# A change to a kernel

A Trainium2 kernel in raw Bass. Each change is traced through the code before it is run; then its result is given, and at the end why.

## The inputs

From the reference program:

~~~python
D_MODEL = 1024
BATCH = 1
SEQ = 256
DEPTH = 2
N_BRANCH = 4
A_HEADS = 4
A_HEAD_DIM = 128
A_WIDTH = A_HEADS * A_HEAD_DIM
IDX_HEADS = 4
IDX_DIM = 64
TOPK_MAX = 256
CB_WIDTH = 512
CB_CONV = 31
CC_WIDTH = 512
CC_CONV = 3
SB_HEADS = 4
SB_HEAD_DIM = 128
SB_WIDTH = SB_HEADS * SB_HEAD_DIM
D_FF = 2816
FFN_CONV = 3
ROPE_THETA = 500000.0
ROT_FRACTION_DIV = 4
BLOCK_Q = 128
NORM_EPS = 1e-6
SPLIT_SIZES = (A_WIDTH, A_WIDTH, A_WIDTH, IDX_HEADS * IDX_DIM, IDX_DIM, IDX_HEADS,
               2 * CB_WIDTH, 3 * CC_WIDTH, 3 * SB_WIDTH, N_BRANCH * D_MODEL)
N_IN = sum(SPLIT_SIZES)
RMS_EPS = 1e-6
Q_BLOCK = 128
MLA_HEADS = 4
MLA_NOPE = 64
MLA_ROPE = 32
MLA_V = 64
MLA_Q_LORA = 256
MLA_KV_LORA = 128
MLA_WIDTH = MLA_HEADS * MLA_V
ROPE_THETA_2 = 10000.0
GDN_HEADS = 4
GDN_DK = 128
GDN_DV = 128
GDN_CONV = 4
GDN_CHUNK = 64
GDN_WIDTH = GDN_HEADS * GDN_DV
MOBA_HEADS = 4
MOBA_DH = 64
MOBA_BLOCK = 256
MOBA_TOPK = 3
MOBA_WIDTH = MOBA_HEADS * MOBA_DH
T5_BUCKETS = 32
def setup_inputs(seed=0):
    out = dict(first_inputs(seed))
    for name, value in second_inputs(seed + 1).items():
        if name != "x":
            out[name + "_2"] = value
    return out
def setup_inputs(seed=0):
    import zlib
    import numpy as np
    out = dict(_drawn_inputs(seed))
    spreads = {}
    factors = {'g_qa': 6.894,
     'g_ka': 6.419,
     'cb_ln_b': 5.441,
     'norm_w_2': 8.0,
     'mla_q_norm_2': 8.0,
     'mla_w_uq_2': 2.901,
     'mla_kv_norm_2': 8.0,
     'gdn_norm_w_2': 8.0,
     't5_table_2': 4.911,
     'final_norm_w_2': 2.782}
    for name, (base, spread) in spreads.items():
        noise = np.random.default_rng([zlib.crc32(name.encode()), seed]).standard_normal(out[name].shape)
        drawn = base * np.exp(spread * noise) if base else spread * noise
        out[name] = __import__('jax').numpy.asarray(drawn.astype(out[name].dtype))
    for name, factor in factors.items():
        out[name] = (out[name] * factor).astype(out[name].dtype)
    return out
~~~

## The kernel

This version passes the check below. Parts that the changes do not touch are left out, as marked.

~~~python
from contextlib import ExitStack
import numpy as np
import concourse.bass as bass
from concourse import mybir
F32 = mybir.dt.float32
I32 = mybir.dt.int32
ALU = mybir.AluOpType
ACT = mybir.ActivationFunctionType
AX = mybir.AxisListType
P = 128
S = 256
D = 1024
L = 2
FF = 2816
NIN1 = 10052
NIN2 = 3752
SLOT = 4 * 512
NSLOT = 3
PART = 2 * 512
NPART = 4
F32R = mybir.dt.float32r
NEG = -1e30
PICKED = -3e38
PL = {}
# ... lines 25 to 30 left out
NPL = _at
ROWS = {"g_q": (0, 128), "g_k": (128, 128), "g_ki": (256, 64)}
CN = {}
# ... lines 34 to 40 left out
NCN = _at
# ... lines 42 to 44 left out
    def __init__(self, sem):
        self.sem, self.n, self.ops, self.seen = sem, 0, [], {}
    def wait(self, *tokens):
        for t in tokens:
            if t is None:
                continue
            if isinstance(t, list):
                self.wait(*t)
            elif self.seen.get(id(t[0]), 0) < t[1]:
                self.seen[id(t[0])] = t[1]
                self.ops.append(lambda e, t=t: e.wait_ge(t[0], t[1]))
    def quiet(self, fn):
        self.ops.append(fn)
    def __call__(self, fn, *after):
        self.wait(*after)
        self.n += 1
        self.ops.append(lambda e: fn(e).then_inc(self.sem, 1))
        return (self.sem, self.n)
    def run(self, e):
        for op in self.ops:
            op(e)
def build(nc, a, out):
    ctx = ExitStack()
    with ctx:
        def sb(name, shape, dt=F32):
            return ctx.enter_context(nc.sbuf_tensor(name, shape, dt))
        def sem(name):
            return ctx.enter_context(nc.semaphore(name))
        banks = [ctx.enter_context(nc.psum_tensor(f"bank{i}", [P, 512], F32)) for i in range(8)]
# ... lines 74 to 93 left out
        fhi = first.enter_context(nc.sbuf_tensor("fhi", [P, 2, 4, S], F32R))
        flo = first.enter_context(nc.sbuf_tensor("flo", [P, 2, 4, S], F32R))
        w1 = first.enter_context(nc.sbuf_tensor("w1", [P, 18568], F32))
        first.close()
        w2 = sb("w2", [P, 24064])
        def part1(o, n):
            assert o + n <= 18568
            return w1[:, o:o + n]
        def c4(ap):
            return ap.rearrange("p (c s) -> p c s", s=S)
# ... lines 104 to 120 left out
        def part2(o, n):
            return w2[:, o:o + n]
# ... lines 123 to 133 left out
        pe, ve, ac, po = (Queue(sem(n)) for n in ("s_pe", "s_dve", "s_act", "s_pool"))
# ... lines 135 to 139 left out
        def con(name, a0=0, a1=None):
            o, w = CN[name]
            return cst[:, o + a0:o + (w if a1 is None else a1)]
        def prm(name, layer, a0=0, a1=None):
            o, w = PL[name]
            o += layer * NPL
            return par[:, o + a0:o + (w if a1 is None else a1)]
        def row(name, layer):
            o, w = ROWS[name]
            return gains[:, layer * 320 + o:layer * 320 + o + w]
        def dma(q, dst, src, s, *after):
            q.wait(*after)
            q.quiet(lambda e: e.dma_start(dst, src).then_inc(s, 16))
        ident = con("ident")
        loads, parts = [], []
        def load(src, cuts):
            k, n = src.shape[1], src.shape[2]
            assert k * n <= SLOT
            for c in cuts:
                parts.append((len(loads),) + c)
            loads.append((src, k, n))
        def load_k8(w, c0, c1):
            for k in (0, 4):
                load(w[:, k:k + 4, c0:c1], [(0, 2, 0, c1 - c0), (2, 4, 0, c1 - c0)])
# ... lines 164 to 181 left out
                def down(i):
                    for k in range(4 * i, min(4 * i + 4, 22), 2):
                        load(w[:, k:k + 2, :], [(0, 2, 0, 512), (0, 2, 512, 1024)])
# ... lines 185 to 208 left out
        def issue(i, *after):
            if i < len(loads):
                src, k, n = loads[i]
                dma(sp, ring[:, i % NSLOT, 0:k * n].rearrange("p (k n) -> p k n", k=k), src,
                    s_slot[i % NSLOT], *after)
# ... lines 214 to 226 left out
        def take():
            j = used[0]
            used[0] += 1
            while cutq[0] <= min(j + NPART - 1, len(parts) - 1) and cutq[0] - NPART < j:
                split_part(cutq[0])
                cutq[0] += 1
            return (j,) + landed.pop(j)
        def done(j, th, tl):
            hi_done[j], lo_done[j] = th, tl
            while cutq[0] <= min(j + NPART, len(parts) - 1):
                split_part(cutq[0])
                cutq[0] += 1
        free = [None] * 8
        turn = {"m": 0, "s": 0}
        def bank(kind):
            b = turn[kind] % 4 + (4 if kind == "s" else 0)
            turn[kind] += 1
            return b, banks[b], free[b]
        def group(o, pairs, *after, start=True, stop=True, tr=False):
            pe.wait(*after)
            tok = None
            for i, (l_, r_) in enumerate(pairs):
                last = i == len(pairs) - 1
                f = (lambda e, l_=l_, r_=r_, i=i, last=last:
                     e.matmul(o, l_, r_, start=start and i == 0, stop=stop and last))
                if last:
                    tok = pe(f)
                else:
                    pe.quiet(f)
            return tok
        def turnover(o, i_, *after):
            k = i_.shape[0]
            return pe(lambda e: e.transpose(o, i_, ident[0:k, 0:k]), *after)
        def vtt(o, i0, i1, op, *after, q=None):
            return (q or ve)(lambda e: e.tensor_tensor(o, i0, i1, op), *after)
        def vts(o, i0, s1, s2, o1, o2, *after, q=None):
            if s2 is None:
                return (q or ve)(lambda e: e.tensor_scalar(o, i0, s1, None, o1), *after)
            return (q or ve)(lambda e: e.tensor_scalar(o, i0, s1, s2, o1, o2), *after)
        def vst(o, i0, s_, i1, o1, o2, *after, q=None):
            return (q or ve)(lambda e: e.scalar_tensor_tensor(out=o, in0=i0, scalar=s_, in1=i1, op0=o1, op1=o2), *after)
        def vcp(o, i_, *after, q=None):
            return (q or ve)(lambda e: e.tensor_copy(o, i_), *after)
        def act(o, i_, f, *after, **kw):
            return ac(lambda e: e.activation(o, i_, f, **kw), *after)
        def half(n):
            return mhalf[:, :].to_broadcast([P, n])
        def bc(ap, shape, ax=1):
            return ap.unsqueeze(ax).to_broadcast(shape)
        def split(h_, l_, src, *after):
            th = act(h_, src, ACT.Copy, *after)
            return [th, vtt(l_, src, h_, ALU.subtract, th)]
        def streamed(nparts, src, t_src, chans=None, toks=None, held=None, k0=0, first_=True, final=True,
                     on=None):
            sh, sl = src
            nb = 2 if toks else (chans + 1) // 2
            if held is None:
                held = [bank("m") for _ in range(nb)]
            for q_ in range(nparts):
                j, wh, wl, th, tl = take()
                kn = wh.shape[1]
                if q_ == 0:
                    pe.wait([h_[2] for h_ in held])
                pe.wait([t_src[c] for c in range(k0 // 2, (k0 + kn + 1) // 2)] if isinstance(t_src, Pairs)
                        else t_src)
                ends = []
                for half_, tok in ((0, th), (1, tl)):
                    pe.wait(tok)
                    w_ = (wh, wl)[half_]
                    todo = []
                    for u in range(2 if toks else chans):
                        for k in range(kn):
                            for s_ in ((sh, sl) if half_ == 0 else (sh,)):
                                if toks:
                                    o = held[u][1][:, 0:toks]
                                    pr = (s_[:, k0 + k, u * P:u * P + P], w_[:, k, 0:toks])
                                    opens = k == 0 and s_ is sh
                                else:
                                    o = held[u // 2][1][:, (u % 2) * S:(u % 2) * S + S]
                                    pr = (w_[:, k, u * P:u * P + P], s_[:, k0 + k, :])
                                    opens = k == 0 and s_ is sh and u % 2 == 0
                                todo.append((o, pr, first_ and q_ == 0 and half_ == 0 and opens,
                                             final and q_ == nparts - 1 and half_ == 1))
                    for n_, (o, pr, st_, sp_) in enumerate(todo):
                        f = (lambda e, o=o, pr=pr, st_=st_, sp_=sp_:
                             e.matmul(o, pr[0], pr[1], start=st_, stop=sp_, skip_group_check=True))
                        if n_ == len(todo) - 1:
                            ends.append(pe(f))
                        else:
                            pe.quiet(f)
                done(j, ends[0], ends[1])
                k0 += kn
                if on:
                    on()
            return held, ends[1]
        assert CN["ident"] == (0, 128)
        dma(sp, x[:, :, :], a["x"][0].rearrange("(t p) d -> p t d", p=P), s_x)
# ... lines 324 to 333 left out
        GAIN = (s_gn, 16)
        CST, PAR, XIN, IDN = (s_c, 16), (s_p, 16), (s_x, 16), (s_id, 16)
# ... lines 336 to 338 left out
        z2 = ve(lambda e: e.memset(ccp[:, :, 0:2], 0.0))
        def normed_T(layer, gname, t_x):
            ts = []
            for tb, nh in ((0, 0), (1, 0), (0, 1), (1, 1)):
                cols = slice(512 * nh, 512 * nh + 512)
                q_ = 2 * tb + nh
                ts.append(act(xn[:, tb, cols], x[:, tb, cols], ACT.Square, t_x[q_], scale=1.0 / 32,
                              accum_out=st[:, q_:q_ + 1]))
            t = vst(st[:, 4:6], st[:, 0:4:2], 1e-6, st[:, 1:4:2], ALU.add, ALU.add, ts)
# ... lines 348 to 370 left out
        def rope(v, nh, half, cos, sin, tmp, t):
            x1, x2 = v[:, :, 0:half], v[:, :, half:2 * half]
            c, s_ = bc(cos, [P, nh, half]), bc(sin, [P, nh, half])
            ts = [vtt(tmp[:, 0], x1, c, ALU.mult, t), vtt(tmp[:, 1], x2, s_, ALU.mult, t),
                  vtt(tmp[:, 2], x2, c, ALU.mult, t), vtt(tmp[:, 3], x1, s_, ALU.mult, t)]
            vtt(x1, tmp[:, 0], tmp[:, 1], ALU.subtract, ts)
            return vtt(x2, tmp[:, 2], tmp[:, 3], ALU.add, ts)
# ... lines 378 to 423 left out
                t = outp(tb, bk, lambda h, kb: (V(h, kb), pt[tb][kb][:, h, :]), tb + 1,
                         [tp[tb], t_v, fr])
                war_pt[tb] = t[0]
                free[b] = t[1]
            yield
        beside = []
        def tick(sides):
            ahead, rest = sides
            for g in list(beside):
                try:
                    next(g)
                except StopIteration:
                    beside.remove(g)
            again = 1 if ahead else 2
            if ahead:
                try:
                    next(ahead[0])
                except StopIteration:
                    ahead.pop(0)
            for _ in range(again):
                if rest:
                    g = rest.pop(0)
                    try:
                        next(g)
                        rest.append(g)
                    except StopIteration:
                        pass
        def drain(sides):
            while sides[0] or sides[1] or beside:
                tick(sides)
        def tables(res):
            t = vcp(posf[:, :], posi[:, :], (s_pos, 16))
# ... lines 456 to 459 left out
            MAGIC = 12582912.0
            TWO = [6.28125, 0.0019350051879882812, 3.019916050561733e-07, 2.0561020951390433e-14]
# ... lines 462 to 489 left out
        def block1(l, t_x):
            t_h = normed_T(l, "g_mix", t_x)
            res = {}
            sides = ([], [])
            hh = (hhi, hlo)
            qk = [A1.rearrange("p (h d) -> p h d", h=8), B1.rearrange("p (h d) -> p h d", h=8)]
            vA = vAf.rearrange("p (t n) -> p t n", t=2)
# ... lines 497 to 501 left out
            F = [(fhi[:, r], flo[:, r]) for r in range(2)]
            def go():
                tick(sides)
            if l == 0:
                sides[0].append(tables(at_start))
            held, t = streamed(4, hh, t_h, chans=4, on=go)
            for p_, (b, bk, _) in enumerate(held):
                tsg = act(sgb[:, 2 * p_:2 * p_ + 2].rearrange("p c s -> p (c s)"), bk[:, :], ACT.Sigmoid, t,
                          res.get("sgb"))
                free[b] = tsg
            held, t = streamed(4, hh, t_h, chans=4, on=go)
            tg = []
            for p_, (b, bk, _) in enumerate(held):
# ... lines 515 to 522 left out
                def add_tap(j, t):
                    last[3] = vtt(cacc[:, 3], cacc[:, 3], tap[:, j % 2], ALU.add, t, last[3], q=po)
                    taps[j % 2] = last[3]
# ... lines 526 to 688 left out
                def outp(tb, bk, pr, nkb, aft):
                    for h in range(4):
                        t = group(bk[:, h * P:h * P + P], [pr(h, kb) for kb in range(nkb)], aft)
                    e_ = split(F[1][0][:, :, tb * P:tb * P + P], F[1][1][:, :, tb * P:tb * P + P],
                               bk[:, :].rearrange("p (h k) -> p h k", h=4), t, res["wo_c"])
                    res["ya", tb] = e_
                    return t, e_
# ... lines 696 to 795 left out
            def short_branch():
                for j in range(3):
                    for c in range(4):
                        wv = prm("cc_w", l, c * 3 + j, c * 3 + j + 1)
                        if j == 0:
                            t = vts(yc[:, c], ccp[:, c, 0:S], wv, None, ALU.mult, None, tc_, PAR, z2)
                        else:
                            t = vst(yc[:, c], ccp[:, c, j:j + S], wv, yc[:, c], ALU.mult, ALU.add, t)
                    yield
                t = vtt(yc, yc, gbS, ALU.mult, t, tb_)
                res["yc"] = split(F[1][0], F[1][1], yc, t)
                yield
            sides[1].append(short_branch())
            mprev = [None] * 4
            for n_b, (bi, key, r) in enumerate(((1, "yb", 0), (2, "yc", 1), (3, "yd", 0), (0, "ya", 1))):
                for hf in range(2):
# ... lines 812 to 828 left out
                    for p_, (b, bk, _) in enumerate(held):
# ... lines 830 to 833 left out
                        if n_b == 0:
                            while ("mask", 1) not in res:
                                tick(sides)
                            mprev[q_] = free[b] = res["sgb"] = vtt(m2, b3, g2, ALU.mult, t, tsg, res["mask", 1])
                        else:
                            free[b] = vtt(g2, b3, g2, ALU.mult, t, tsg)
                            mprev[q_] = res["sgb"] = vtt(m2, m2, g2, ALU.add, free[b], mprev[q_],
                                                         q=ve if n_b == 3 else po)
                        if n_b == 3 and hf == 1:
                            mprev[q_] = split(hhi[:, 2 * q_:2 * q_ + 2], hlo[:, 2 * q_:2 * q_ + 2], m2,
                                              mprev[q_], t_gate)
                res["wo_" + "abcd"[bi]] = t
            drain(sides)
            t_x = row_out((hhi, hlo), mprev, t_x)
            t_h = normed_T(l, "g_ffn", t_x)
            z3 = ve(lambda e: e.memset(gpad[:, :, :, 0:2], 0.0), t_x)
            acc = [bank("s") for _ in range(4)]
            fre = [None, None]
# ... lines 852 to 856 left out
            def down(i6, kn, tf):
                t_nh = [None, None]
                for k in range(0, kn, 2):
                    for nh in range(2):
                        _, t_nh[nh] = streamed(1, F[i6 % 2], tf, toks=512, held=[acc[nh], acc[2 + nh]], k0=k,
                                         first_=i6 == 0 and k == 0, final=i6 == 5 and k == kn - 2)
                        if i6 == 5 and k == kn - 2:
                            add_half(acc, nh, t_nh[nh], t_xo)
                fre[i6 % 2] = t_nh[1]
                return t_nh
            for i6 in range(6):
                n = 4 if i6 < 5 else 2
                held, t = streamed(4, hh, t_h, chans=n)
                ty = [None] * 4
                for p_, (b, bk, _) in enumerate(held):
# ... lines 872 to 883 left out
                    lastg[p_] = ty[2 * p_ + 1]
                held, t = streamed(4, hh, t_h, chans=n)
                t1 = act(sg[:, 0:n], y[:, 0:n], ACT.Sigmoid, ty[0:n])
                t1 = vtt(y[:, 0:n], y[:, 0:n], sg[:, 0:n], ALU.mult, t1)
# ... lines 888 to 899 left out
            return t_xo
        def add_half(acc, nh, t, t_xo):
            for tb in range(2):
                b, bk = acc[2 * tb + nh][0:2]
                xs = x[:, tb, nh * 512:nh * 512 + 512]
                free[b] = t_xo[2 * tb + nh] = vtt(xs, bk[:, :], xs, ALU.add, t)
        def row_out(src, t_src, t_x, order=(0, 1, 2, 3), before=None, on=None):
            acc = [bank("m") for _ in range(4)]
            t_xo = [None] * 4
            for n, c in enumerate(order):
                if before:
                    before(c)
                calm[0] = n > 1
                for nh in range(2):
                    _, t = streamed(1, src, t_src[c], toks=512, held=[acc[nh], acc[2 + nh]], k0=2 * c,
                                    first_=n == 0, final=n == 3, on=on)
                    if n == 3:
                        add_half(acc, nh, t, t_xo)
            calm[0] = False
            return t_xo
        def bias_tiles():
            yield
            for h in range(4):
                b, bk, fr = bank("s")
                t = group(bk[:, 0:S], [(bufB[:, 0:128], bufA[:, h * S:(h + 1) * S])], (s_bi, 64), (s_fl, 16), fr)
                t = vcp(bia[:, h, :], bk[:, 0:S], t)
                free[b] = t
                t_bias[0] = vtt(bia[:, h, 128:256], bia[:, h, 128:256], con("causal"), ALU.add, t)
                yield
        t_bias = [None]
        def block2(l, t_x):
            z4 = ve(lambda e: e.memset(gdp[:, :, :, 0:3], 0.0), t_x)
            dma(ac, wuq[:, :, :], a["mla_w_uq_2"][l].rearrange("(k p) n -> p k n", p=P), s_u, t_x)
            dma(ac, wukv[:, :], a["mla_w_ukv_2"][l], s_u)
            t_wu = (s_u, 32 * (l + 1))
            t_h = normed_T(l, "norm2", t_x)
            res = {}
            sides = ([], [])
            if l == 0:
                for h in range(4):
                    dma(ac, bufA[:, h * S:(h + 1) * S], a["toep"][h], s_bi, (s_sc, 16), t_x)
                dma(ac, bufB[:, 0:128], a["flip"], s_fl)
                sides[1].append(bias_tiles())
            yT = mer
            m0 = xn[:, :, 0:416]
            mtmp = xn[:, :, 416:1024]
            hh = (hhi, hlo)
            def go():
                tick(sides)
            qm = [bufA[:, 0:384].rearrange("p (h d) -> p h d", h=4), bufB[:, 0:384].rearrange("p (h d) -> p h d", h=4)]
            km = [bufA[:, 384:768].rearrange("p (h d) -> p h d", h=4), bufB[:, 384:768].rearrange("p (h d) -> p h d", h=4)]
            vm = [bufA[:, 768:1024], bufB[:, 768:1024]]
            lgs = [bufC[:, :], bufD[:, :]]
            cqT = bufE[:, 0:512].rearrange("p (k s) -> p k s", k=2)
            ckT = bufE[:, 512:768]
            qmT = bufF[:, :].rearrange("p (h s) -> p h s", s=S)
# ... lines 956 to 1021 left out
                def mask(tb, hp):
                    return bc(mk0 if tb == 0 else mk1, [P, 2, P * (tb + 1)])
# ... lines 1024 to 1032 left out
                def mqT(h, tb):
                    return cq[64 * (h % 2):64 * (h % 2) + 64, h // 2, tb * P:tb * P + P]
                def mkT(h, k0, k1):
                    return ck[64 * (h % 2):64 * (h % 2) + 64, h // 2, k0:k1]
                def mask2(tb, hp):
                    return bia[:, hp:hp + 3:2, 128:256] if tb == 0 else bia[:, hp:hp + 3:2, :]
# ... lines 1039 to 1044 left out
            def pair_out(name, c0, gname):
                def outp(tb, bk, pr, nkb, aft):
                    for h in range(4):
                        o = bk[64 * (h % 2):64 * (h % 2) + 64, (h // 2) * P:(h // 2) * P + P]
                        t = group(o, [pr(h, kb) for kb in range(nkb)], aft)
                    e_ = act(yT[:, c0:c0 + 2, tb * P:tb * P + P],
                             bk[:, 0:2 * P].rearrange("p (h k) -> p h k", h=2), ACT.Copy, t)
                    res[name, tb] = e_
                    return t, e_
                return outp
# ... lines 1055 to 1060 left out
            def cell(n):
                o = nst[0]
                nst[0] += n
                return st[:, o:o + n]
# ... lines 1065 to 1081 left out
            def decay_prep(t_rows):
                b, bk, fr = bank("s")
                for tb in range(2):
                    t = turnover(bk[:, 8 * tb:8 * tb + 8], rows8[:, tb * P:tb * P + P], t_rows, fr)
                free[b] = tbg = vcp(bg, bk[:, 0:16].rearrange("p (t n) -> p t n", t=2), t)
                t = act(beta, bg[:, :, 0:4], ACT.Sigmoid, tbg)
                ta = vtt(t4a, bg[:, :, 4:8], bc(prm("dtb", l), [P, 2, 4]), ALU.add, tbg)
                t1 = act(t4b, t4a, ACT.Abs, ta)
                t1 = act(t4b, t4b, ACT.Exp, t1, scale=-1.0)
                t1 = act(t4b, t4b, ACT.Ln, t1, bias=1.0)
                t2 = act(ea, prm("alog", l), ACT.Exp)
                t1 = vst(t4a, t4a, 0.0, t4b, ALU.max, ALU.add, t1, t2)
                t1 = vst(gv, t4a, -1.0, bc(ea, [P, 2, 4]), ALU.mult, ALU.mult, t1, t)
                for _ in range(3):
                    yield
                b, bk, fr = bank("s")
                for tb in range(2):
                    t = group(bk[:, 16 * tb:16 * tb + 4], [(con("tri"), gv[:, tb])], t1, fr)
                    t = group(bk[:, 16 * tb + 4:16 * tb + 8], [(con("blk"), gv[:, tb])])
                    t = group(bk[:, 16 * tb + 8:16 * tb + 12], [(con("half0"), gv[:, tb])])
                    t = group(bk[:, 16 * tb + 12:16 * tb + 16], [(con("half1"), gv[:, tb])])
                v = bk[:, 0:32].rearrange("p (t n) -> p t n", t=2)
                t2 = vcp(gc, v[:, :, 0:4], t)
                t3 = vts(ngc, v[:, :, 0:4], -1.0, None, ALU.mult, None, t)
                t4 = vtt(edl, v[:, :, 4:8], gc, ALU.subtract, t2)
                t5 = act(gend.rearrange("p t c h -> p t (c h)"), v[:, :, 8:16], ACT.Exp, t3, t4)
                t6 = act(egc, gc, ACT.Exp, t2)
                t7 = act(edl, edl, ACT.Exp, t4)
                free[b] = [t4, t5]
                res["dec"] = [t3, t7]
                yield
            nz = [0]
            lastg = [None, None]
            def conv4(dst, ci, tag):
                held, t = streamed(4, hh, t_h, chans=4, on=go)
                te = []
                for p_, (b, bk, _) in enumerate(held):
                    free[b] = t1 = act(gdp[:, p_, :, 3:259], bk[:, :].rearrange("p (c s) -> p c s", c=2), ACT.Copy,
                                       t, lastg[p_], z4)
                    te.append(t1)
                war = res.get("silu")
                def taps():
                    tj = [None] * 4
                    for p_ in range(2):
                        for k4 in range(4):
                            for j in range(2):
                                c = 2 * p_ + j
                                wv = prm("gdn_w", l, (ci + c) * 4 + k4, (ci + c) * 4 + k4 + 1)
                                if k4 == 0:
                                    tj[c] = vts(dst[:, c], gdp[:, p_, j, 0:S], wv, None, ALU.mult, None, te[p_])
                                else:
                                    tj[c] = vst(dst[:, c], gdp[:, p_, j, k4:k4 + S], wv, dst[:, c],
                                                ALU.mult, ALU.add, tj[c])
                        lastg[p_] = tj[2 * p_:2 * p_ + 2]
                        if p_ == 0:
                            yield
                    tm_ = []
                    for p_ in range(2):
                        d2 = dst[:, 2 * p_:2 * p_ + 2].rearrange("p c s -> p (c s)")
                        tmp = sgb[:, 2 * p_:2 * p_ + 2].rearrange("p c s -> p (c s)")
                        t1 = act(tmp, d2, ACT.Sigmoid, tj[2 * p_:2 * p_ + 2], war)
                        tm_.append((d2, tmp, t1))
                    yield
                    for d2, tmp, t1 in tm_:
                        res["silu"] = t1 = vtt(d2, d2, tmp, ALU.mult, t1)
                    res[tag] = t1
                    yield
                g = taps()
                next(g)
                beside.append(g)
            ktk = big[:, 20 * S:24 * S].rearrange("p (t n) -> p t n", t=2)
# ... lines 1153 to 1155 left out
            LT = bufI[:, :].rearrange("p (t n) -> p t n", t=2)
            AT = bufJ[:, :].rearrange("p (t n) -> p t n", t=2)
            qg = vc
            TT, Mm = halves(part2(23040, 1024)), halves(bufH)
            T_ = halves(big[:, 4 * S:8 * S])
            BT = halves(yT[:, 2:6].rearrange("p c s -> p (c s)"))
            WT = kc
            U = qc
            Ut = U.rearrange("p h s -> p (h s)").rearrange("p (t n) -> p t n", t=2)
            Sst = [gs[:, h // 2, h % 2] for h in range(4)]
            def delta():
                def turned(src, q_, tag, junk, after=None):
                    out_, tn_ = [], []
                    for tb in range(2):
                        b, bk, fr = bank("s")
                        for h in range(4):
                            t = turnover(bk[:, h * P:h * P + P], src[:, h, tb * P:tb * P + P], fr, res[tag])
                        tn_ += [act(junk[:, (4 * tb + h) * P:(4 * tb + h + 1) * P], bk[:, h * P:h * P + P],
                                    ACT.Square, t, after, accum_out=ss[:, q_, tb, h:h + 1]) for h in range(4)]
                        free[b] = tn_[-4:]
                        out_.append((b, bk))
                    t = vts(ss[:, q_], ss[:, q_], 1e-6, None, ALU.add, None, tn_)
                    return out_, vtt(rs[:, q_].rearrange("p t h -> p (t h)"), ss[:, q_].rearrange("p t h -> p (t h)"),
                                     half(8), ALU.pow, t, q=po)
                while "kc" not in res:
                    yield
                kb_, tk_ = turned(kc, 0, "kc", bufH)
                yield
                yield
                t1 = vtt(r1, rs[:, 0], beta, ALU.mult, tk_, res["dec"])
                t4 = vst(cw, r1, -1.0, egc, ALU.mult, ALU.mult, t1)
                t5 = vtt(ckk, rs[:, 0], edl, ALU.mult, tk_)
                for tb, (b, bk) in enumerate(kb_):
                    v3 = bk[:, :].rearrange("p (h d) -> p h d", h=4)
                    vtt(ktk[:, tb].rearrange("p (h d) -> p h d", h=4), v3, bc(cw[:, tb], [P, 4, P], 2),
# ... lines 1191 to 1194 left out
                def q4(v):
                    return v.rearrange("p (h d) -> p h d", h=4)
                def scores(tb, src, dst, dec, *after):
                    b, bk, fr = bank("s")
                    for h in range(4):
                        t = group(bk[:, h * P:h * P + P],
                                  [(kc[:, h, tb * P:tb * P + P], src[:, h, tb * P:tb * P + P])], fr, *after)
                    for h in range(4):
                        sl = slice(h * P, h * P + P)
                        tt = vst(dst[:, tb, sl], bk[:, sl], rs[:, 0, tb, h:h + 1], dec[:, tb, sl],
                                 ALU.mult, ALU.mult, t, *after)
                    free[b] = tt
                    return tt
# ... lines 1208 to 1216 left out
                    tDm.append(act(Dm[:, tb], Dm[:, tb], ACT.Exp, tt))
                    b, bk, fr = bank("s")
                    for h in range(4):
                        t = turnover(bk[:, h * P:h * P + P], r1[:, tb, h:h + 1].to_broadcast([P, P]), fr, t1)
                    t_r1.append((b, bk, t))
                yield
                for tb, (b, bk, t) in enumerate(t_r1):
                    td = vtt(q4(Dm[:, tb]), q4(Dm[:, tb]), bc(con("tri"), [P, 4, P]), ALU.mult, tDm[tb])
                    free[b] = tDm[tb] = vtt(LT[:, tb], Dm[:, tb], bk[:, :], ALU.mult, t, td)
                yield
                yield
                for tb in range(2):
                    tt = scores(tb, kc, LT, LT, tDm[tb])
                    l3 = q4(LT[:, tb])
                    res["L", tb] = vtt(l3, l3, bc(con("strict"), [P, 4, P]), ALU.mult, tt)
                yield
                def others():
                    while "qc" not in res:
                        yield
                    yield
                    yield
                    _, tq = turned(qc, 1, "qc", bufJ)
                    yield
                    tq = vts(rs[:, 1], rs[:, 1], float(P) ** -0.5, None, ALU.mult, None, tq)
                    res["rqq"] = tq = vtt(r3, rs[:, 1], rs[:, 1], ALU.mult, tq)
                    for tb in range(2):
                        res["A", tb] = scores(tb, qc, AT, Dm, tq)
                    yield
                    while "vc" not in res:
                        yield
                    yield
                    yield
                    tt3 = []
                    for tb in range(2):
                        b, bk, fr = bank("s")
                        for h in range(4):
                            t = turnover(bk[:, h * P:h * P + P], vc[:, h, tb * P:tb * P + P], fr, res["vc"])
                        free[b] = vtt(q4(vb[:, tb]), q4(bk[:, :]), bc(beta[:, tb], [P, 4, P], 2), ALU.mult, t)
                        tt3.append(free[b])
                        yield
                    for tb in range(2):
                        b, bk, fr = bank("s")
                        for h in range(4):
                            t = turnover(bk[:, h * P:h * P + P], egc[:, tb, h:h + 1].to_broadcast([P, P]), fr)
                        free[b] = vtt(qg[:, :, tb * P:tb * P + P], qc[:, :, tb * P:tb * P + P], q4(bk[:, :]),
                                      ALU.mult, t, tt3)
                        res["qg"] = free[b]
                        yield
                beside.append(others())
                cur = {}
                for lv in range(6):
                    tB = [vtt(BT[tb].rearrange("p (h d) -> p h d", h=4),
                              LT[:, tb].rearrange("p (h d) -> p h d", h=4),
# ... lines 1270 to 1326 left out
                            res["A", 1])
                    free[b] = t
                    tW.append(t)
                yield
                while "qg" not in res:
                    yield
                yield
                tqg = res["qg"]
                tS = None
                for c in range(4):
                    tb, hf = c // 2, c % 2
                    rows = slice(64 * hf, 64 * hf + 64)
                    cols = slice(tb * P + 64 * hf, tb * P + 64 * hf + 64)
# ... lines 1340 to 1348 left out
                    def one(o, pr, *after, start=False, stop=False):
                        return pe(lambda e: e.matmul(o, pr[0], pr[1], start=start, stop=stop,
                                                     skip_group_check=True), *after)
                    bo, bko, fro = bank("s")
                    if c:
                        for h in range(4):
                            one(bko[:, h * 64:h * 64 + 64], (Sst[h], qg[:, h, cols]), tqg, fro, start=h == 0)
                    if c < 3:
                        b, bk, fr = bank("s")
# ... lines 1358 to 1406 left out
            (b, bk, fr) = bank("m")
            pe.wait(fr, list(t_h))
            j, wh, wl, th, tl = take()
            ends = []
            for half_, tok in ((0, th), (1, tl)):
                pe.wait(tok)
                prs = [((wh, wl)[half_][:, k, :], s_[:, k, :]) for k in range(8)
                       for s_ in ((hhi, hlo) if half_ == 0 else (hhi,))]
                ends.append(group(bk[0:8, 0:S], prs, start=half_ == 0, stop=half_ == 1))
            done(j, *ends)
            rows8 = part2(23040, S)[0:8]
            free[b] = t_rows = act(rows8, bk[0:8, 0:S], ACT.Copy, ends[1])
            sides[0].append(decay_prep(t_rows))
            sides[0].append(delta())
            conv4(qc, 0, "qc")
            held, t = streamed(4, hh, t_h, toks=416, on=go)
            tm = []
            for tb, (b, bk, _) in enumerate(held):
                free[b] = act(m0[:, tb], bk[:, 0:416], ACT.Copy, t)
                tm.append(free[b])
            sides[1].append(latent())
            conv4(vc, 8, "vc")
            t_pad += lastg
            cq = gm[:, 0:512].rearrange("p (c s) -> p c s", s=S)
            ck = gm[:, 512:1024].rearrange("p (c s) -> p c s", s=S)
            cv = gm[:, 1024:1536].rearrange("p (t n) -> p t n", t=2)
            held, t = streamed(4, hh, t_h, chans=4, on=go)
            ins = []
            for p_, (b, bk, _) in enumerate(held):
                dst = (cq if p_ == 0 else ck).rearrange("p c s -> p (c s)")
                free[b] = act(dst, bk[:, :], ACT.Copy, t, scale=0.125 if p_ == 0 else 1.0)
                ins.append(free[b])
            def silu_of(b, bk, dst, tmp, *after):
                d2 = dst.rearrange("p c s -> p (c s)")
                t1 = act(tmp, bk[:, :], ACT.Sigmoid, *after)
                free[b] = vtt(d2, bk[:, :], tmp, ALU.mult, t1)
                return free[b]
            heldv, heldg = [bank("m") for _ in range(2)], [bank("m")]
            t, tv = both(heldv, heldg, t_h, go)
            for tb, (b, bk, _) in enumerate(heldv):
                free[b] = res["cv"] = act(cv[:, tb], bk[:, 0:256], ACT.Copy, t)
            res["moba_in"] = ins
            tcg = silu_of(heldg[0][0], heldg[0][1], cgs, sgb[:, 0:2].rearrange("p c s -> p (c s)"), t, res["silu"])
            held, t = streamed(4, hh, t_h, chans=2, on=go)
            tmg = silu_of(held[0][0], held[0][1], mgs, sgb[:, 2:4].rearrange("p c s -> p (c s)"), t, res["silu"])
            held, t = streamed(4, hh, t_h, chans=4, on=go)
            t_last = t
            while ("moba", 1) not in res or "T_free" not in res:
                tick(sides)
            tfin = [None] * 4
            def finish(c, *after):
                tfin[c] = split(hhi[:, 2 * c:2 * c + 2], hlo[:, 2 * c:2 * c + 2], yT[:, 2 * c:2 * c + 2],
                                t_last, *after)
            for name, c0, g, tg_ in (("mla", 0, mgs, tmg), ("moba", 6, cgs, tcg)):
                finish(c0 // 2, vtt(yT[:, c0:c0 + 2], yT[:, c0:c0 + 2], g, ALU.mult, tg_, res[name, 0],
                                    res[name, 1]))
            for p_, (b, bk, _) in enumerate(held):
                res["zs"] = silu_of(b, bk, zs[:, 2 * p_:2 * p_ + 2],
                                    sgb[:, 2 * p_:2 * p_ + 2].rearrange("p c s -> p (c s)"), t, tcg, tmg,
                                    res["T_free"])
            def rest_of(c):
                if c in (1, 2) and tfin[c] is None:
                    drain(sides)
                    for c_ in (1, 2):
                        finish(c_, res["gdn", c_ - 1])
            return row_out(hh, tfin, t_x, (0, 3, 1, 2), before=rest_of, on=go)
        def both(hv, hg, t_h, go):
            pe.wait([h_[2] for h_ in hv + hg], list(t_h))
            k0 = 0
            for q_ in range(4):
                j, wh, wl, th, tl = take()
                ends = []
                for half_, tok in ((0, th), (1, tl)):
                    pe.wait(tok)
                    w_ = (wh, wl)[half_]
                    for u in range(4):
                        for k in range(2):
                            for s_ in ((hhi, hlo) if half_ == 0 else (hhi,)):
                                opens = q_ == 0 and half_ == 0 and k == 0 and s_ is hhi and u != 3
                                if u < 2:
                                    o = hv[u][1][:, 0:256]
                                    l_, r_ = s_[:, k0 + k, u * P:u * P + P], w_[:, k, 0:256]
                                else:
                                    o = hg[0][1][:, (u - 2) * S:(u - 2) * S + S]
                                    l_, r_ = w_[:, k, u * P:u * P + P], s_[:, k0 + k, :]
                                stp = q_ == 3 and half_ == 1
                                f = (lambda e, o=o, l_=l_, r_=r_, opens=opens, stp=stp:
                                     e.matmul(o, l_, r_, start=opens, stop=stp, skip_group_check=True))
                                if u == 3 and k == 1 and (half_ == 1 or s_ is hlo):
                                    ends.append(pe(f))
                                else:
                                    pe.quiet(f)
                done(j, ends[0], ends[1])
                k0 += 2
                go()
            return ends[1], None
        fnw = mer[:, 0:4].rearrange("p c s -> p (c s)")
        t_x = [XIN] * 4
        for l in range(L):
            t_x = block1(l, t_x)
        for l in range(L):
            t_x = block2(l, t_x)
        dma(ac, fnw, a["final_w"], s_fn, t_x)
        ts = [act(xn[:, tb], x[:, tb], ACT.Square, t_x, accum_out=st[:, tb:tb + 1]) for tb in range(2)]
        t = vts(st[:, 2:4], st[:, 0:2], 1.0 / D, 1e-6, ALU.mult, ALU.add, ts)
        t = vtt(st[:, 4:6], st[:, 2:4], half(2), ALU.pow, t, q=po)
        for tb in range(2):
# ... lines 1514 to 1520 left out
        def _(e):
            sp.run(e)
        @block.gpsimd
        def _(e):
            po.run(e)
        @block.scalar
        def _(e):
            ac.run(e)
        @block.vector
        def _(e):
            ve.run(e)
        @block.tensor
        def _(e):
            pe.run(e)
def shape_constants():
    c = np.zeros((P, NCN), np.float32)
    def put(name, m):
        o, w = CN[name]
        c[0:m.shape[0], o:o + w] = m
# ... lines 1540 to 1574 left out
        def ch(v):
            v = v.reshape(-1, v.shape[-1] // P, P)
            return v.transpose(2, 1, 0).reshape(P, -1)
        def rows(v):
            return np.broadcast_to(v[None, :], (P, v.shape[0]))
# ... lines 1580 to 1591 left out
BIGS = ["x", "w_in", "w_oa", "w_ob", "w_oc", "w_od", "w_merge", "w_ffn_gate", "w_ffn_up", "w_ffn_down",
        "w_in_2", "mla_w_uq_2", "mla_w_ukv_2", "w_out_2", "t5_table_2"]
def kernel(**inputs):
# ... lines 1595 to 1604 left out
    for n, v in feed.items():
        arrays[f"in_{n}"] = v
        a[n] = nc.dram_tensor(f"in_{n}", v.shape, mybir.dt.from_np(v.dtype), kind="ExternalInput").ap()
    out = nc.dram_tensor("out_x", (1, S, D), F32, kind="ExternalOutput").ap()
    scratch = nc.dram_tensor("toeplitz", (4, 512), F32, kind="Internal")
# ... lines 1610 to 1616 left out
~~~

## The check

Each version is built for the chip and then run in the instruction-level simulator with its race detector on. The run must end, and the outputs must be finite and agree with the reference within bounds. A version can fail by a data race, a semaphore race, a deadlock, NaN or inf, wrong values, a read of memory that it has not written, or a refusal by the build. The simulator fills memory that was never written with NaN and refuses most reads of bytes that still belong to an earlier tile.

## Change 1, to the kernel above

~~~diff
--- before.py
+++ after.py
@@ -277,7 +277,7 @@
             th = act(h_, src, ACT.Copy, *after)
             return [th, vtt(l_, src, h_, ALU.subtract, th)]
         def streamed(nparts, src, t_src, chans=None, toks=None, held=None, k0=0, first_=True, final=True,
-                     on=None):
+                     on=None, mid=None):
             sh, sl = src
             nb = 2 if toks else (chans + 1) // 2
             if held is None:
@@ -314,6 +314,8 @@
                             ends.append(pe(f))
                         else:
                             pe.quiet(f)
+                    if mid and half_ == 0:
+                        mid()
                 done(j, ends[0], ends[1])
                 k0 += kn
                 if on:
@@ -427,6 +429,12 @@
                 free[b] = t[1]
             yield
         beside = []
+        def tick_ahead(ahead):
+            if ahead:
+                try:
+                    next(ahead[0])
+                except StopIteration:
+                    ahead.pop(0)
         def tick(sides):
             ahead, rest = sides
             for g in list(beside):
@@ -435,11 +443,7 @@
                 except StopIteration:
                     beside.remove(g)
             again = 1 if ahead else 2
-            if ahead:
-                try:
-                    next(ahead[0])
-                except StopIteration:
-                    ahead.pop(0)
+            tick_ahead(ahead)
             for _ in range(again):
                 if rest:
                     g = rest.pop(0)
@@ -903,7 +907,7 @@
                 b, bk = acc[2 * tb + nh][0:2]
                 xs = x[:, tb, nh * 512:nh * 512 + 512]
                 free[b] = t_xo[2 * tb + nh] = vtt(xs, bk[:, :], xs, ALU.add, t)
-        def row_out(src, t_src, t_x, order=(0, 1, 2, 3), before=None, on=None):
+        def row_out(src, t_src, t_x, order=(0, 1, 2, 3), before=None, on=None, mid=None):
             acc = [bank("m") for _ in range(4)]
             t_xo = [None] * 4
             for n, c in enumerate(order):
@@ -912,7 +916,7 @@
                 calm[0] = n > 1
                 for nh in range(2):
                     _, t = streamed(1, src, t_src[c], toks=512, held=[acc[nh], acc[2 + nh]], k0=2 * c,
-                                    first_=n == 0, final=n == 3, on=on)
+                                    first_=n == 0, final=n == 3, on=on, mid=mid)
                     if n == 3:
                         add_half(acc, nh, t, t_xo)
             calm[0] = False
@@ -946,6 +950,8 @@
             hh = (hhi, hlo)
             def go():
                 tick(sides)
+            def step():
+                tick_ahead(sides[0])
             qm = [bufA[:, 0:384].rearrange("p (h d) -> p h d", h=4), bufB[:, 0:384].rearrange("p (h d) -> p h d", h=4)]
             km = [bufA[:, 384:768].rearrange("p (h d) -> p h d", h=4), bufB[:, 384:768].rearrange("p (h d) -> p h d", h=4)]
             vm = [bufA[:, 768:1024], bufB[:, 768:1024]]
@@ -1092,7 +1098,7 @@
                 t2 = act(ea, prm("alog", l), ACT.Exp)
                 t1 = vst(t4a, t4a, 0.0, t4b, ALU.max, ALU.add, t1, t2)
                 t1 = vst(gv, t4a, -1.0, bc(ea, [P, 2, 4]), ALU.mult, ALU.mult, t1, t)
-                for _ in range(3):
+                for _ in range(5):
                     yield
                 b, bk, fr = bank("s")
                 for tb in range(2):
@@ -1113,7 +1119,7 @@
             nz = [0]
             lastg = [None, None]
             def conv4(dst, ci, tag):
-                held, t = streamed(4, hh, t_h, chans=4, on=go)
+                held, t = streamed(4, hh, t_h, chans=4, on=go, mid=step)
                 te = []
                 for p_, (b, bk, _) in enumerate(held):
                     free[b] = t1 = act(gdp[:, p_, :, 3:259], bk[:, :].rearrange("p (c s) -> p c s", c=2), ACT.Copy,
@@ -1179,9 +1185,11 @@
                                      half(8), ALU.pow, t, q=po)
                 while "kc" not in res:
                     yield
+                for _ in range(2):
+                    yield
                 kb_, tk_ = turned(kc, 0, "kc", bufH)
-                yield
-                yield
+                for _ in range(4):
+                    yield
                 t1 = vtt(r1, rs[:, 0], beta, ALU.mult, tk_, res["dec"])
                 t4 = vst(cw, r1, -1.0, egc, ALU.mult, ALU.mult, t1)
                 t5 = vtt(ckk, rs[:, 0], edl, ALU.mult, tk_)
@@ -1220,6 +1228,7 @@
                         t = turnover(bk[:, h * P:h * P + P], r1[:, tb, h:h + 1].to_broadcast([P, P]), fr, t1)
                     t_r1.append((b, bk, t))
                 yield
+                yield
                 for tb, (b, bk, t) in enumerate(t_r1):
                     td = vtt(q4(Dm[:, tb]), q4(Dm[:, tb]), bc(con("tri"), [P, 4, P]), ALU.mult, tDm[tb])
                     free[b] = tDm[tb] = vtt(LT[:, tb], Dm[:, tb], bk[:, :], ALU.mult, t, td)
@@ -1229,6 +1238,7 @@
                     tt = scores(tb, kc, LT, LT, tDm[tb])
                     l3 = q4(LT[:, tb])
                     res["L", tb] = vtt(l3, l3, bc(con("strict"), [P, 4, P]), ALU.mult, tt)
+                yield
                 yield
                 def others():
                     while "qc" not in res:
@@ -1260,7 +1270,8 @@
                             t = turnover(bk[:, h * P:h * P + P], egc[:, tb, h:h + 1].to_broadcast([P, P]), fr)
                         free[b] = vtt(qg[:, :, tb * P:tb * P + P], qc[:, :, tb * P:tb * P + P], q4(bk[:, :]),
                                       ALU.mult, t, tt3)
-                        res["qg"] = free[b]
+                        if tb:
+                            res["qg"] = free[b]
                         yield
                 beside.append(others())
                 cur = {}
@@ -1330,7 +1341,6 @@
                 yield
                 while "qg" not in res:
                     yield
-                yield
                 tqg = res["qg"]
                 tS = None
                 for c in range(4):
@@ -1419,7 +1429,7 @@
             sides[0].append(decay_prep(t_rows))
             sides[0].append(delta())
             conv4(qc, 0, "qc")
-            held, t = streamed(4, hh, t_h, toks=416, on=go)
+            held, t = streamed(4, hh, t_h, toks=416, on=go, mid=step)
             tm = []
             for tb, (b, bk, _) in enumerate(held):
                 free[b] = act(m0[:, tb], bk[:, 0:416], ACT.Copy, t)
@@ -1430,7 +1440,7 @@
             cq = gm[:, 0:512].rearrange("p (c s) -> p c s", s=S)
             ck = gm[:, 512:1024].rearrange("p (c s) -> p c s", s=S)
             cv = gm[:, 1024:1536].rearrange("p (t n) -> p t n", t=2)
-            held, t = streamed(4, hh, t_h, chans=4, on=go)
+            held, t = streamed(4, hh, t_h, chans=4, on=go, mid=step)
             ins = []
             for p_, (b, bk, _) in enumerate(held):
                 dst = (cq if p_ == 0 else ck).rearrange("p c s -> p (c s)")
@@ -1442,14 +1452,14 @@
                 free[b] = vtt(d2, bk[:, :], tmp, ALU.mult, t1)
                 return free[b]
             heldv, heldg = [bank("m") for _ in range(2)], [bank("m")]
-            t, tv = both(heldv, heldg, t_h, go)
+            t, tv = both(heldv, heldg, t_h, go, step)
             for tb, (b, bk, _) in enumerate(heldv):
                 free[b] = res["cv"] = act(cv[:, tb], bk[:, 0:256], ACT.Copy, t)
             res["moba_in"] = ins
             tcg = silu_of(heldg[0][0], heldg[0][1], cgs, sgb[:, 0:2].rearrange("p c s -> p (c s)"), t, res["silu"])
-            held, t = streamed(4, hh, t_h, chans=2, on=go)
+            held, t = streamed(4, hh, t_h, chans=2, on=go, mid=step)
             tmg = silu_of(held[0][0], held[0][1], mgs, sgb[:, 2:4].rearrange("p c s -> p (c s)"), t, res["silu"])
-            held, t = streamed(4, hh, t_h, chans=4, on=go)
+            held, t = streamed(4, hh, t_h, chans=4, on=go, mid=step)
             t_last = t
             while ("moba", 1) not in res or "T_free" not in res:
                 tick(sides)
@@ -1469,8 +1479,8 @@
                     drain(sides)
                     for c_ in (1, 2):
                         finish(c_, res["gdn", c_ - 1])
-            return row_out(hh, tfin, t_x, (0, 3, 1, 2), before=rest_of, on=go)
-        def both(hv, hg, t_h, go):
+            return row_out(hh, tfin, t_x, (0, 3, 1, 2), before=rest_of, on=go, mid=step)
+        def both(hv, hg, t_h, go, step):
             pe.wait([h_[2] for h_ in hv + hg], list(t_h))
             k0 = 0
             for q_ in range(4):
@@ -1496,6 +1506,8 @@
                                     ends.append(pe(f))
                                 else:
                                     pe.quiet(f)
+                    if half_ == 0:
+                        step()
                 done(j, ends[0], ends[1])
                 k0 += 2
                 go()
~~~

### Trace

1. Hunks in order.
- `streamed` gains `mid`, called once per part, after the hi half's matmuls and before the lo half's `pe.wait(tok)`.
- `tick_ahead(ahead)` is the old middle section of `tick`, which now calls it.
- `row_out` passes `mid` through.
- `block2` defines `step()`, which advances `sides[0]` only.
- `decay_prep` has 5 empty yields in place of 3.
- `conv4`, the `toks=416` stream, the three later streams, `both` and the closing `row_out` pass `step`.
- `delta` gains 2 yields before `turned(kc...)`, 4 in place of 2 after it, one after the `t_r1` turnovers and one after the `kc` scores.
- `others` sets `res["qg"]` only at `tb == 1`.
- `delta` loses the yield after the `qg` loop.
No tensor, semaphore or shape is new. PSUM use stays with "m" banks 0-3 and "s" banks 4-7.

2. Can a side step between the halves disturb the stream's open accumulation? The stream holds banks from `bank("m")`, `turn % 4`, so 0-3. The printed side work takes `bank("s")`, which adds 4. The Trainium skill's PSUM page says a start clears bits only in its own bank and quadrants. A start in bank 4-7 therefore leaves the bits of banks 0-3 set, and the lo half still adds. Matmuls complete in program order, so `ends[0]` and `ends[1]` remain valid for their halves.

3. Does the part ring see a half-finished part? `done(j, ends[0], ends[1])` still follows both halves. The printed generators call neither `take` nor `done`, so `cutq`, `landed` and `hi_done` do not move inside `step`. The lo wait is recorded after the side work, and its token came from `take`, already emitted. Printed waits name only tokens that exist at emission, so every such wait points backwards. No wait cycle arises here.

4. Can a generator be re-entered? `step` runs from `streamed` or `both`, called by the main body. None of the printed parts of `delta` and `decay_prep` calls a stream. During `conv4` calls before the two appends, `sides[0]` is empty and `if ahead:` makes `step` a no-op. `rest_of` drains before its part is taken, outside any generator.

5. `decay_prep` through `conv4(qc)`, parts 1-4: mid1 is next 1, go1 is 2, mid2 3, go2 4, mid3 5, go3 6. The sixth sets `res["dec"]`. mid4 stops and pops it, and go4 gives `delta` its first turn. `delta` cannot start before the pop, so `res["dec"]` exists when `r1` is computed.

6. First trips of `delta`. If `kc` was the preceding conv, its taps emit the sigmoid at go1 and set `res["kc"]` at go2. go4 therefore leaves the `while`. In the `toks=416` stream mid1 is the second added yield and go1 emits `turned(kc, 0, "kc", bufH)`. Turns mid2, go2, mid3 are waiting and go3 computes `r1`, `cw`, `ckk`, `ktk`. Every consumer uses tokens `tk_` and `res["dec"]`, so the order does not rest on the yields.

7. `turned` leaves two banks in `kb_`, with `free[b]` naming only the ACT squares, while VectorE reads them later. Could another user take them in between? From go1 to go3 the rest list gets a turn after `delta` in go1 and in go2: two turns. The old form, two yields with one turn per tick, also gave two. Starting on a mid gives two as well. During this span `latent` is not yet appended, and the `qc` taps take no bank. At `l == 0` `bias_tiles` takes one bank per turn, so even two would not wrap onto the held pair. It closes.

8. The `t_r1` pair is held across one more yield. Two `delta` turns span exactly one tick's rest turn, as one yield did before. `others` is appended only later. Exposure to other bank users does not grow.

9. The opposite exposure: a rest generator holding an "s" bank across its own yield now has two `delta` turns in the gap. `bias_tiles` takes and frees within a turn, and the printed end of the attention helper sets `free[b] = t[1]` before its yield. `others` also frees in the turn that takes. The middle of attend, latent and sparse is left out.

10. `others` runs only from `tick`, while `delta` now runs twice per part: the main hazard. Taking no hidden yields, `others` is appended about go2 of `conv4(vc)`. Its turns are: go3 and go4 waiting; next stream go1 `turned(qc)`, go2 both `scores` setting `res["A", 0]` and `res["A", 1]`, go3 and go4 waiting. In `both`, go1 and go2 write `vb`, and go3 and go4 write `qg`.

11. `WT = kc` overwrites what the `A` scores read, and the printed tail waits on `res["A", 1]`. A missing key would raise at build. From the append to `A` is about eight `delta` turns. Between lie six levels `lv`; their yields or a guard are left out. Two yields per level would take twelve turns. Printed lines show no early arrival.

12. `U = qc` and `qg = vc`. The `qg` writes read `qc` and wait on `tt3`, both `vb` writes. Under the old assignment a `delta` turn at a mid after `tb == 0` could have picked up the first token, leaving columns 128-255 of `qg` unwritten. Is that now reachable? `if tb:` delays the key until the second write. `tqg` is that write's VectorE token, whose count also covers `tb == 0` and both `vb` writes. Removing the following yield removes no wait: `one(..., tqg, fro, ...)` keeps it.

13. `zs` shares storage freed under `res["T_free"]`. The `while` before `finish` still requires that key, and `silu_of` still waits on its token. If `delta` reached the gated output before `res["zs"]` existed, a lookup without a guard would fail. After `qg` there are sixteen turns in the last two streams. The gate's lines are left out. The old wait loop, too, could run `delta` any number of turns before `zs`, limited only by moba's progress, so arrival before `zs` is not a state peculiar to the change.

14. `rows8` and `TT` share `part2(23040, ...)`. `decay_prep` reads `rows8` in its first turn, and its results feed `res["dec"]`, which `delta` waits on before its own chain. More turns cannot reverse that.

15. `row_out` with `mid`: order 0, 3, 1, 2. `tfin[1]` and `tfin[2]` are filled by `rest_of` after a drain and before `t_src[c]` is read. During chunks 0 and 3 `delta` may write `yT[:, 2:6]`, while those stream parts read only channels 0-1 and 6-7 of `hhi`/`hlo`.

16. Weighing. The riskiest new access is `delta` reading `qg` and `vb` at the quicker pace; `if tb: res["qg"] = free[b]` closes it. What remains is a hidden key lookup or a bank held in left-out generators. Nothing printed leads to a failure, so a pass is forecast.

Verdict before the run: it passes the check (chance of passing: 80 in 100).

### Result

The version passed the check.

## Why change 1 passed

A near version failed with a data race:

~~~text
RaceCondition: Single-core race (core 0)
WRITE(w2) without proper synchronization with prior op READ(w2) which is DVE instruction #1243, but this WRITE is only synchronized with DVE instructions through #1242.
Prior Instruction I-6454 : DVE TensorTensor wait:S[s_pe]>=1289 out=[dt.float32@w2_set+4224:[[24064, 128], [256, 4], [1, 128]]] in=[dt.float32@w2_set+2176:[[24064, 128], [256, 4], [1, 128]], dt.float32@bank4_set:[[512, 128], [1, 512]]] op=AluOpType.mult  update:S[s_dve]++1
Current Instruction I-6456 : DVE TensorCopy wait:S[s_pe]>=1293 out=[dt.float32@w2_set+1542144:[[24064, 64], [1, 512]]] in=[dt.float32@bank5_set+32768:[[512, 64], [1, 512]]]  update:S[s_dve]++1
~~~

From that version to this one:

~~~diff
--- before.py
+++ after.py
@@ -1271,5 +1271,6 @@
                         free[b] = vtt(qg[:, :, tb * P:tb * P + P], qc[:, :, tb * P:tb * P + P], q4(bk[:, :]),
                                       ALU.mult, t, tt3)
-                        res["qg"] = free[b]
+                        if tb:
+                            res["qg"] = free[b]
                         yield
                 beside.append(others())
~~~

The riskiest point is `qg = vc` beside `U = qc`. `others` makes `qg` in two turns, each reading one column half of `qc`, and `delta` later copies its result into `U`, the same bytes.

In the near version, `res["qg"] = free[b]` ran for both `tb`. In the message, the prior DVE #1243 reads at 2176 = 2048 + 128 and writes at 4224 = 4096 + 128: the `tb == 1` product. The current copy starts at 1542144 = 64 × 24064 + 2048: rows 64 to 127 of `U`. It is synchronized only through #1242, the DVE instruction just before that product; the printed lines do not show which one that is. With the early key, `tqg` can hold the token of the `tb == 0` product, which does not cover #1243. The rule, that a write must be ordered after the earlier read of its bytes even on one engine, comes from the message.

The kernel before the change had the same assignment, but `tick` gave `delta` one turn after `beside`, and the `yield` before `tqg = res["qg"]` let `others` emit `tb == 1` first. The change removes that yield and adds turns through `step`. `if tb:` delays the key until the second product exists, so `tqg` covers both.

On a chip. No chip run of this version is shown, and a pass in the simulator leaves that open.

The trace in hindsight. The forecast was right. Step 12 decided it: the key appears only with the second product, and its token covers the first. Step 12 described the early key's danger as `qg` columns left unwritten; the near run reports the other side, `U` overwriting `qc` that #1243 reads. It also left out that the old kernel was protected by the removed yield. Steps 9, 10, 11 and 13 leaned on left-out lines (side generators, yields per level, the gate); the passing result settles those doubts for the simulator run.

To carry over. When a coroutine gains turns or loses a yield, check that each key it polls is set, or its token read, only after the last of the producer's pieces, and that the token stored, or another wait, covers every read of storage that the poller will overwrite.
